# A change to a kernel

A Trainium2 kernel in raw Bass. Each change is traced through the code before it is run; then its result is given, and at the end why.

## The inputs

From the reference program:

~~~python
D_MODEL = 1024
BATCH = 1
SEQ = 512
DEPTH = 1
HEAD_DIM = 64
BLK = 128
NEG_INF = -1e30
SWA_WINDOW = 128
A_Q_HEADS = 4
A_KV_HEADS = 2
A_GROUP = A_Q_HEADS // A_KV_HEADS
A_COLS = (A_Q_HEADS + 2 * A_KV_HEADS) * HEAD_DIM
DILATED_PAIRS = ((128, 1), (512, 4), (2048, 16))
B_N_GROUPS = len(DILATED_PAIRS)
B_HEADS_PER_GROUP = 4
B_HEADS = B_N_GROUPS * B_HEADS_PER_GROUP
B_COLS = 3 * B_HEADS * HEAD_DIM
SEQ_ALIGN = BLK * max(d for _, d in DILATED_PAIRS)
C_HEADS = 8
C_NOPE = 64
C_ROPE = 32
C_V = 64
Q_LORA = 256
KV_LORA = 128
ROPE_THETA = 10000.0
C_COLS = Q_LORA + KV_LORA + C_ROPE
N_IN = A_COLS + B_COLS + C_COLS
D_MIX = A_Q_HEADS * HEAD_DIM + B_HEADS_PER_GROUP * HEAD_DIM + C_HEADS * C_V
N_BUCKETS = 32
MAX_DISTANCE = 2048
N_BIAS_HEADS = A_Q_HEADS + B_HEADS
N_GROUPS = 4
EXPERTS_PER_GROUP = 8
N_EXPERTS = N_GROUPS * EXPERTS_PER_GROUP
TOP_K = 2
D_EXPERT = 256
ROW_BLK = 256
DEEPNORM_ALPHA = (2 * DEPTH) ** 0.25
DEEPNORM_BETA = (8 * DEPTH) ** -0.25
def setup_inputs(seed=0):
    out = dict(first_inputs(seed))
    for name, value in second_inputs(seed + 1).items():
        if name != "x":
            out[name + "_2"] = value
    return out
def setup_inputs(seed=0):
    import zlib
    import numpy as np
    out = dict(_drawn_inputs(seed))
    spreads = {}
    factors = {'sinks': 8.0,
     'rel_bias': 3.714,
     'mla_q_norm': 7.32,
     'mla_kv_norm': 3.995,
     'b_route_group': 4.434,
     'b_route_expert': 3.605,
     'norm_cross_2': 8.0,
     'norm_mem_2': 8.0,
     'norm_ffn_2': 2.768,
     'ev_attn_qk_gain_2': 8.0,
     'ev_mlstm_gain_2': 5.754,
     'od_na_qk_gain_2': 8.0,
     'od_na_rpb_2': 7.076,
     'od_diff_qk_gain_2': 7.369,
     'od_diff_lambda_2': 3.546,
     'od_diff_gain_2': 7.238,
     'ca_qk_gain_2': 8.0}
    for name, (base, spread) in spreads.items():
        noise = np.random.default_rng([zlib.crc32(name.encode()), seed]).standard_normal(out[name].shape)
        drawn = base * np.exp(spread * noise) if base else spread * noise
        out[name] = jnp.asarray(drawn.astype(out[name].dtype))
    for name, factor in factors.items():
        out[name] = (out[name] * factor).astype(out[name].dtype)
    return out
~~~

## The kernel

This version passes the check below. Parts that the changes do not touch are left out, as marked.

~~~python
import math
import numpy as np
import concourse.bass as bass
from concourse import mybir
from contextlib import ExitStack
F32 = mybir.dt.float32
F32R = mybir.dt.float32r
U32 = mybir.dt.uint32
ALU = mybir.AluOpType
ACT = mybir.ActivationFunctionType
AX_X = mybir.AxisListType.X
P = 128
T, D = 512, 1024
NB, KD = T // P, D // P
HD = 64
# ... lines 16 to 21 left out
C_QK = C_NOPE + C_ROPE
# ... lines 23 to 26 left out
N_GROUPS, PER_GROUP = 4, 8
N_EXPERTS, D_EXPERT = N_GROUPS * PER_GROUP, 256
ROWS = 64
N_OVER = (2 * T - 1) // ROWS
N_SLOT_BLOCKS = N_EXPERTS + N_OVER
ALPHA = 2 ** 0.25
GRID_W, NA_ROWS, NA_COLS = 64, 8, 16
# ... lines 34 to 38 left out
MEM = 256
# ... lines 40 to 43 left out
PAD_C = 2 * GRID_W - 1
def constant_tables():
# ... lines 46 to 51 left out
    half = np.eye(GRID_W, dtype=f)[::-1]
# ... lines 53 to 67 left out
    def blocks(a):
# ... lines 69 to 79 left out
    names, parts, at, offs = list(out), [], 0, {}
# ... lines 81 to 98 left out
    nb = T5_BUCKETS // 2
# ... lines 100 to 106 left out
def column_layout():
# ... lines 108 to 113 left out
    at, offs = 0, {}
# ... lines 115 to 121 left out
class Tally:
    def __init__(self, sem, step, marks):
        self.sem, self.step, self.marks, self.n = sem, step, marks, 0
    def up(self, *event):
        self.n += self.step
        if event:
            self.marks[event] = (self.sem, self.n)
        return self.sem, self.step
    def note(self, *event):
        self.marks[event] = (self.sem, self.n)
    def now(self):
        return self.sem, self.n
class Quiet:
    def value_load(self, *_, **__):
        return 1
# ... lines 137 to 142 left out
        self.hi, self.lo = hi, lo
class Banks:
    def __init__(self, tiles):
        self.tiles, self.at = tiles, {}
# ... lines 147 to 151 left out
        before, self.freed[b], self.at[key] = self.freed[b], freed, b
# ... lines 153 to 157 left out
    def of(self, *key):
        return self.tiles[self.at.get(key, 0)]
class Region:
    def __init__(self, nc, at, end):
        self.nc, self.at, self.end, self.top = nc, at, end, at
    def tile(self, name, shape, dt=F32):
        size = (int(np.prod(shape[1:])) * 4 + 31) // 32 * 32
        t = self.nc.alloc_sbuf_tensor_at(name, shape, dt, offset=self.at)
        self.at += size
        assert self.at <= self.end, (name, self.at, self.end)
        self.top = max(self.top, self.at)
        return t
    def rest(self):
        return Region(self.nc, self.at, self.end)
class Lane:
    def __init__(self, tag, tallies, gu, down, gathered, stored, banks):
# ... lines 174 to 181 stand in the diff
    with ctx:
        marks, counting, tallies_all = {}, [True], []
        def sem(name):
            return ctx.enter_context(nc.semaphore(name))
        def landing(name):
            return tally_of(sem(name + "_landed"), 16)
# ... lines 188 to 190 left out
        def after(*event):
            if counting[0]:
                return marks.get(event, (TENSOR.sem, 1))
            return marks[event]
        TENSOR, VECTOR, SCALAR, GPSIMD = (tally_of(sem(n + "_done"), 1) for n in ("pe", "dve", "act", "pool"))
        W_IN = [landing(f"raw{i}") for i in range(N_RAW)]
# ... lines 197 to 203 stand in the diff
        main_banks = [ctx.enter_context(nc.psum_tensor(f"bank{i}", [P, 512], F32)) for i in range(8)]
        banks = Banks(main_banks)
        lanes = []
        for tag in ("first", "over"):
# ... lines 208 to 215 stand in the diff
        over_left = sem("over_left")
        FIRST, OVER = lanes
        lo_end, hi_end = (nc.sbuf_base + 31) // 32 * 32, nc.sbuf_usable_end // 32 * 32
        kept = Region(nc, lo_end, hi_end)
        n_const = max(a + w for a, w in OFF.values())
        n_col = max(a + w for a, w in COL.values())
        const = kept.tile("const", [P, n_const])
        cols = kept.tile("cols", [P, n_col])
# ... lines 224 to 235 stand in the diff
        hT = Halves(kept.tile("hT_hi", [P, KD, T], F32R), kept.tile("hT_lo", [P, KD, T], F32R))
        w_at = kept.at
        raws = [kept.tile(f"raw{i}", [P, RAW]) for i in range(N_RAW)]
        halves = [Halves(kept.tile(f"w_hi{i}", [P, RAW], F32R), kept.tile(f"w_lo{i}", [P, RAW], F32R)) for i in range(2)]
        stage_at = kept.at
        def region(at=None):
            return Region(nc, stage_at if at is None else at, hi_end)
        def con(name):
            a, w = OFF[name]
            return const[:, a:a + w]
# ... lines 246 to 251 left out
        ident = con("ident")
        n_first = OFF["ident"][1]
        def own(e, tally):
            if tally.n:
                e.wait_ge(*tally.now())
            return e
        def take(pe, key, *freed, hold=False, pool=banks):
            tile, before = pool.next(key, freed, hold)
            for event in before:
                pe.wait_ge(*after(*event))
            return tile
        def product(pe, dst, pairs, *event, tally=TENSOR):
            for i, (w, m) in enumerate(pairs):
                ins = pe.matmul(dst, w, m, start=(i == 0), stop=(i == len(pairs) - 1))
            ins.then_inc(*tally.up(*event))
# ... lines 267 to 275 left out
        def meet(e, stage):
            for name in ENGINES:
                e.wait_ge(*after("end", stage, name))
        stream, linear = [], {}
        def plan(stage, *tasks, pooled=False):
            linear[stage] = []
            for t, task in enumerate(tasks):
                kt, width = task["kt"], task["width"]
                nk = kt if kt * width <= RAW else RAW // width
# ... lines 285 to 289 left out
        def task(w, c0, width, outs=None, kt=KD, nb=NB, plain=False):
# ... lines 291 to 294 left out
        def load(sp, i):
# ... lines 296 to 298 left out
            t, k0, nk = p["task"], p["k0"], p["nk"]
            place = raw[:, 0:nk * t["width"]].rearrange("p (k n) -> p k n", k=nk)
            for d, w, c0, n in t["cols"]:
                src = w.rearrange("(k p) n -> p k n", p=P)[:, k0:k0 + nk, c0:c0 + n]
# ... lines 303 to 328 left out
        def tensor_linear(pe, stage, inT):
            for i, t, k0, nk in linear[stage]:
# ... lines 331 to 336 left out
                for o, (form, *at) in enumerate(job["outs"]):
                    for k in range(nk):
                        c, first, last = k0 + k, k0 + k == 0, k0 + k == job["kt"] - 1
                        if form == "tok":
                            tok, at_c = slice(at[0] * P, (at[0] + 1) * P), slice(at[1], at[1] + at[2])
                            ins = product3(pe, accs[o][:, 0:at[2]], (inT.hi[:, c, tok], inT.lo[:, c, tok]),
                                           (whi[:, k, at_c], wlo[:, k, at_c]), first, last)
                        else:
                            at_c = slice(at[0], at[0] + P)
                            ins = product3(pe, accs[o][:, 0:at[1]], (whi[:, k, at_c], wlo[:, k, at_c]),
# ... lines 347 to 370 left out
        def scalar_out(a, stage, t, o, dst, scale=None):
            a.wait_ge(*after(stage, "sum", t, o))
            src = banks.of(stage, t, o)[:, 0:dst.shape[-1]]
# ... lines 374 to 377 left out
        def vector_out(v, stage, t, o, dst, scale=None):
            v.wait_ge(*after(stage, "sum", t, o))
            src = banks.of(stage, t, o)[:, 0:dst.shape[-1]]
# ... lines 381 to 384 left out
        def tensor_turn(pe, stage, kt, src, nb=NB):
# ... lines 386 to 404 left out
                    v.tensor_tensor(lo, bank, hi, ALU.subtract).then_inc(*VECTOR.up(stage, "lo", k))
                else:
                    v.scalar_tensor_tensor(lo, bank, gain(k), hi, ALU.mult, ALU.subtract).then_inc(*VECTOR.up(stage, "lo", k))
# ... lines 408 to 469 left out
        def scalar_stack(a, stage, heads, hi, gain=None):
# ... lines 471 to 478 left out
                v.scalar_tensor_tensor(low, banks.of(stage, "turned", h)[HD:, :], 1.0 if gain is None else gain[HD:, :],
                                       low.bitcast(F32), ALU.mult, ALU.subtract).then_inc(*VECTOR.up(stage, "lo", h))
        def vector_stack_keys(v, stage, heads, hi, lo, gain=None):
            for h in heads:
                v.wait_ge(*after(stage, "hi", h))
                v.scalar_tensor_tensor(lo(h), banks.of(stage, "turned", h)[:, :], 1.0 if gain is None else gain,
                                       hi(h).bitcast(F32), ALU.mult, ALU.subtract).then_inc(*VECTOR.up(stage, "lo", h))
# ... lines 486 to 558 left out
        def vector_biased(v, z, i, biases, init=-3e38):
            nmax, _, spare = z.stats(i)
            tile, at, first = z.prob(i), 0, init
            if i >= len(z.probs):
                v.wait_ge(*after(z.stage, "t", i - len(z.probs), z.chunks(i - len(z.probs))[-1][0]))
            for s, (bias, (n, _)) in enumerate(zip(biases, z.jobs[i]["scores"])):
# ... lines 565 to 569 left out
                first = spare
# ... lines 571 to 600 left out
        def gpsimd_skew(g, stage, scr, loads, tiles):
            for i, (h, width, c0) in enumerate(loads):
                if i >= 2:
                    g.wait_ge(*after(stage, "flipped", i - 2))
                src = bass.AP(scr.tensor, h * scr.shape[1] + c0, [[1, P], [1, width]])
# ... lines 606 to 672 left out
        def sync_start(sp):
            sp.dma_start(x[:, :, :], I["x"].rearrange("(b p) d -> p b d", p=P)).then_inc(*X_IN.up("x in"))
            for i in range(first_of_second):
                load(sp, i)
        def gpsimd_start(g):
            g.dma_start(const[:, 0:n_first], I["tables"][:, 0:n_first]).then_inc(*CONST0.up("ident in"))
            g.dma_start(const[:, n_first:], I["tables"][:, n_first:]).then_inc(*CONST1.up("const in"))
            g.dma_start(cols[:, :], I["columns"]).then_inc(*COLS_IN.up("cols in"))
            g.dma_start(rows[:, :], I["rows"].to_broadcast([P, N_ROW])).then_inc(*ROWS_IN.up("rows in"))
# ... lines 682 to 689 left out
        mem = region()
        biasA = mem.tile("biasA", [P, A_HEADS, 256])
        tmp = mem.rest()
        hot = tmp.tile("hot", [N_BUCKETS + 1, 4 * NREL])
        tab = tmp.tile("tab", [N_BUCKETS + 1, BIAS_HEADS])
        vecs = tmp.tile("vecs", [4, 4, NREL])
        skewA = [tmp.tile(f"skewA{i}", [P, 512]) for i in range(2)]
        scr = nc.dram_tensor("bias_vectors", (BIAS_HEADS, NREL), F32, kind="Internal").ap()
        loadsA = [(h, 256, 256) for h in range(A_HEADS)]
        qA = mem.tile("qA", [P, 2, T])
        kA = mem.tile("kA", [P, T])
        vA = mem.tile("vA", [P, NB, 128])
# ... lines 702 to 707 left out
        for n in range(NB):
            k0 = max(n - 1, 0)
            for h in range(A_HEADS):
                lo = HD * (h // 2)
                q = qA[lo:lo + HD, h % 2, n * P:(n + 1) * P]
                jobs.append(dict(scores=[((n + 1 - k0) * P, [(q, kA[lo:lo + HD, k0 * P:(n + 1) * P])])],
                                 v=[vA[:, b, lo:lo + HD] for b in range(k0, n + 1)], place=(h * HD, HD)))
        attA = Attention("A", jobs, probA, turnedA, A_HEADS, stA)
        def gpsimd_a(g):
            g.dma_start(hot[:, :], I["hot"]).then_inc(*HOT_IN.up("hot in"))
            g.dma_start(tab[0:N_BUCKETS, :], I["rel_bias"]).then_inc(*TAB_IN.up("tab in"))
            g.wait_ge(*after("vecs", 3, 512))
            g.dma_start(scr.rearrange("(c h) u -> h c u", c=4), vecs[:, :, :]).then_inc(*VEC_OUT.up("vecs out"))
            g.wait_ge(*after("vecs out"))
            gpsimd_skew(g, "bA", scr, loadsA, skewA)
            end("bA", "pool")
        def tensor_a(pe):
            pe.wait_ge(*after("x in"))
            pe.wait_ge(*after("ident in"))
# ... lines 727 to 738 left out
            pe.wait_ge(*after("x", "lo", KD - 1))
# ... lines 740 to 799 left out
        mem = region()
# ... lines 801 to 871 left out
        mem = region()
# ... lines 873 to 898 left out
        def tensor_c(pe):
            tensor_linear(pe, "C", hT)
            pe.wait_ge(*after("C", "lat", NB - 1, 1))
            for k in range(3):
                bank = take(pe, ("C", "turned", k), ("C", "latT", k))
                for b in range(NB):
                    ins = pe.transpose(bank[:, b * P:(b + 1) * P], lat[:, b, k * P:(k + 1) * P], ident)
# ... lines 906 to 910 left out
            for b in range(NB):
# ... lines 912 to 919 left out
                for side, src in enumerate((q_tok[b % 2], k_tok[b % 2])):
                    for h0 in (0, 4):
                        bank = take(pe, ("C", "head", b, side, h0), ("C", "headT", b, side, h0))
                        for h in range(4):
                            ins = pe.transpose(bank[0:C_QK, h * P:(h + 1) * P], src[:, h0 + h, :], ident)
# ... lines 925 to 1023 left out
        mem = region()
# ... lines 1025 to 1029 left out
        def gpsimd_o(g):
# ... lines 1031 to 1034 left out
            g.dma_start(gb1[:, :, :].rearrange("p a d -> p (a d)"), LN[:, 0:2 * D].to_broadcast([P, 2 * D])).then_inc(*GB_IN.up("gb1"))
        def tensor_o(pe):
            tensor_turn(pe, "yO", KD, y_block)
            pe.wait_ge(*after("yO", "lo", KD - 1))
            tensor_linear(pe, "O", hT)
# ... lines 1040 to 1045 left out
        def vector_o(v):
            vector_turn(v, "yO", KD, hT)
            def empty(v, t, o):
                half = slice(t * 512, (t + 1) * 512)
                v.wait_ge(*after("O", "sum", t, o))
                v.scalar_tensor_tensor(r1[:, o, half], x[:, o, half], ALPHA, banks.of("O", t, o)[:, :], ALU.mult, ALU.add,
                                       accum_out=sums1[:, o, t:t + 1]).then_inc(*VECTOR.up("O", "out", t, o))
            vector_linear(v, "O", empty)
            v.wait_ge(*after("gb1"))
# ... lines 1055 to 1066 stand in the diff
        em = mem.tile("em", [P, NB, NG, PER_GROUP])
        picked = mem.tile("picked", [P, 2, NB, NE])
        grp = mem.tile("grp", [P, NB, NG])
        eg = mem.tile("eg", [P, NB, NG])
        cand = mem.tile("cand", [P, NB, NE])
# ... lines 1072 to 1074 left out
        both = mem.tile("both", [P, NB, NE])
        per_e = mem.tile("per_e", [P, 6, NE])
        pair = mem.tile("pair", [P, NE, NE])
# ... lines 1078 to 1129 stand in the diff
            pe.wait_ge(*after("wr lo"))
            pe.wait_ge(*after("route", "lo", KD - 1))
            for b in range(NB):
                bank = take(pe, ("route", b), ("lg", b))
                blk = slice(b * P, (b + 1) * P)
                for k in range(KD):
                    ins = product3(pe, bank[:, 0:NG + NE], (hT.hi[:, k, blk], hT.lo[:, k, blk]),
                                   (wr.hi[:, k, :], wr.lo[:, k, :]), k == 0, k == KD - 1)
                ins.then_inc(*TENSOR.up("route", "sum", b))
            rank = take(pe, ("rank",), ("ranked",))
            total = take(pe, ("total",), ("counted",))
            pe.wait_ge(*after("both"))
            for b in range(NB):
# ... lines 1143 to 1152 stand in the diff
            scalar_turn(a, "route", KD, hT)
            a.wait_ge(*after("wr in"))
            a.copy(wr.hi[:, :, :], wr_raw[:, :, :]).then_inc(*SCALAR.up("wr hi"))
# ... lines 1156 to 1162 left out
        def vector_pick(v, dst, vals, n, best):
# ... lines 1164 to 1166 left out
            own(v, VECTOR).tensor_scalar(c, c, -1e4, 1e4, ALU.mult, ALU.add).then_inc(*VECTOR.up())
            own(v, VECTOR).tensor_tensor(c, c, iota[:, 0:n].unsqueeze(1).to_broadcast([P, NB, n]), ALU.add).then_inc(*VECTOR.up())
            own(v, VECTOR).tensor_reduce(least[:, :], c, AX_X, ALU.min).then_inc(*VECTOR.up())
# ... lines 1170 to 1176 stand in the diff
                            ALU.subtract).then_inc(*VECTOR.up("wr lo"))
            bias = rows[:, ROW_LAYOUT["b_group"][0]:ROW_LAYOUT["b_group"][0] + NG + NE]
            for b in range(NB):
                v.wait_ge(*after("route", "sum", b))
                v.tensor_tensor(lg[:, b, :], banks.of("route", b)[:, 0:NG + NE], bias, ALU.add).then_inc(*VECTOR.up("lg", b))
            vector_pick(v, grp[:, :, :], lg[:, :, 0:NG], NG, top[:, 0, :])
            own(v, VECTOR).tensor_tensor(eg[:, :, :], lg[:, :, 0:NG], last(top[:, 0, :], NG), ALU.subtract).then_inc(*VECTOR.up("eg"))
# ... lines 1184 to 1187 left out
            v.tensor_tensor(em[:, :, :, :], lg[:, :, NG:].rearrange("p b (g e) -> p b g e", g=NG),
                            grp[:, :, :].unsqueeze(3).to_broadcast(wide), ALU.mult).then_inc(*VECTOR.up())
            own(v, VECTOR).tensor_scalar(grp[:, :, :], grp[:, :, :], -1.0, -NEG, ALU.add, ALU.mult).then_inc(*VECTOR.up())
            own(v, VECTOR).tensor_tensor(em[:, :, :, :], em[:, :, :, :],
                                         grp[:, :, :].unsqueeze(3).to_broadcast(wide), ALU.add).then_inc(*VECTOR.up())
# ... lines 1193 to 1221 left out
            own(v, VECTOR).tensor_scalar(over_e[:, :], over_f[:, :], float(NE - 1), None, ALU.min).then_inc(*VECTOR.up())
            v.tensor_copy(over_n[:, :], last_row[:, NE - 1:NE]).then_inc(*VECTOR.up("over"))
            v.tensor_scalar(home, iota, float(ROWS), None, ALU.mult).then_inc(*VECTOR.up())
            v.tensor_scalar(away, first_row, float(ROWS), float((NE - 1) * ROWS), ALU.mult, ALU.add).then_inc(*VECTOR.up())
            own(v, VECTOR).tensor_tensor(away, away, home, ALU.subtract).then_inc(*VECTOR.up())
            ranks = banks.of("rank")[:, 0:NB * NE].rearrange("p (b e) -> p b e", b=NB)
            c = cand[:, :, :]
            own(v, VECTOR).tensor_scalar(c, ranks, float(ROWS), None, ALU.is_ge).then_inc(*VECTOR.up())
            own(v, VECTOR).tensor_tensor(c, c, away.unsqueeze(1).to_broadcast([P, NB, NE]), ALU.mult).then_inc(*VECTOR.up())
            own(v, VECTOR).tensor_tensor(c, c, ranks, ALU.add).then_inc(*VECTOR.up("ranked"))
            own(v, VECTOR).tensor_tensor(c, c, home.unsqueeze(1).to_broadcast([P, NB, NE]), ALU.add).then_inc(*VECTOR.up())
            for i in range(2):
# ... lines 1234 to 1288 stand in the diff
        def tensor_experts(pe, z):
# ... lines 1290 to 1350 stand in the diff
            for t in (z.T, z.V, z.S):
                e.wait_ge(*after(z.tag, "end", t.sem.name))
        def end_lane(z, t):
# ... lines 1354 to 1360 stand in the diff
            with pe.If(used != 0):
                meet_lane(pe, FIRST)
                tensor_experts(pe, OVER)
                end_lane(OVER, OVER.T)
                meet_lane(pe, OVER)
# ... lines 1366 to 1379 left out
        def vector_moe(v):
# ... lines 1381 to 1384 left out
            with v.If(used != 0):
                meet_lane(v, FIRST)
                vector_experts(v, OVER)
                end_lane(OVER, OVER.V)
                meet_lane(v, OVER)
            v.nop().then_inc(over_left, 1)
# ... lines 1391 to 1411 stand in the diff
        mem = region()
        r2 = mem.tile("r2", [P, NB, D])
        rows0 = mem.tile("rows0", [P, NB, D])
# ... lines 1415 to 1417 left out
        def gpsimd_combine(g):
            g.dma_start(gb2[:, :, :].rearrange("p a d -> p (a d)"), LN[:, 2 * D:4 * D].to_broadcast([P, 2 * D])).then_inc(
                *GB_IN.up("gb2"))
            for b in range(NB):
                for c in range(2):
                    i = c * NB + b
                    g.indirect_dma_start((rows0 if c else y)[:, b, :], None, y_dram,
                                         bass.IndirectOffsetOnAxis(dest[:, i:i + 1], 0)).then_inc(*PICK[i].up("picked", i))
# ... lines 1426 to 1463 left out
        mem = region()
# ... lines 1465 to 1567 left out
        mem = region()
# ... lines 1569 to 1888 left out
        FFN = [Ffn(l) for l in range(2)]
# ... lines 1890 to 2104 left out
        mem = region()
# ... lines 2106 to 2313 left out
        for tally in tallies_all:
# ... lines 2315 to 2335 left out
def arrange(inputs):
# ... lines 2337 to 2356 left out
    columns = np.concatenate([parts[k] for k in offs], 1)
    rows = np.concatenate([a["sinks"].ravel(), a["b_route_group"].ravel(), a["b_route_expert"].ravel(),
                           a["ev_gate_bias_2"].ravel(), a["ev_attn_qk_gain_2"].ravel(),
# ... lines 2360 to 2372 stand in the diff
    }
    for l in range(2):
# ... lines 2375 to 2388 left out
~~~

## The check

Each version is built for the chip and then run in the instruction-level simulator with its race detector on. The run must end, and the outputs must be finite and agree with the reference within bounds. A version can fail by a data race, a semaphore race, a deadlock, NaN or inf, wrong values, a read of memory that it has not written, or a refusal by the build. The simulator fills memory that was never written with NaN and refuses most reads of bytes that still belong to an earlier tile.

## Change 1, to the kernel above

~~~diff
--- before.py
+++ after.py
@@ -174,8 +174,7 @@
         self.tag, (self.T, self.V, self.S, self.G) = tag, tallies
         self.gu, self.down, self.gathered, self.stored, self.banks = gu, down, gathered, stored, banks
 RAW, N_RAW = 2048, 2
-N_GU = N_DOWN = 4
-N_XG, AHEAD, N_YO = 5, 4, 3
+N_RING, N_XG, N_YO = 5, 3, 3
 KV = "k"
 def build(nc, I, OFF, COL, out):
     ctx = ExitStack()
@@ -197,7 +196,7 @@
         X_IN, CONST0, CONST1, COLS_IN, ROWS_IN = (landing(n) for n in ("x", "const0", "const1", "cols", "rows"))
         HOT_IN, TAB_IN, VEC_OUT, GB_IN, MEM_IN = (landing(n) for n in ("hot", "tab", "vecs", "gb", "mem"))
         SKEW = [landing(f"skew{i}") for i in range(2)]
-        WR_IN, X_OUT, CLEAR, LIST_IN, REST = (landing(n) for n in ("w_route", "tokens", "cleared", "listed", "rest"))
+        WR_IN = landing("w_route")
         SCATTER = [landing(f"scattered{i}") for i in range(8)]
         PICK = [landing(f"picked{i}") for i in range(8)]
         OUT = landing("out")
@@ -208,8 +207,8 @@
             tallies = (TENSOR, VECTOR, SCALAR, GPSIMD)
             if lanes:
                 tallies = [tally_of(sem(f"over_{n}_done"), 1) for n in ("pe", "dve", "act", "pool")]
-            lanes.append(Lane(tag, tallies, [landing(f"{tag}_gate_up{i}") for i in range(N_GU)],
-                              [landing(f"{tag}_down{i}") for i in range(N_DOWN)],
+            lanes.append(Lane(tag, tallies, [landing(f"{tag}_gate_up{i}") for i in range(N_RING)],
+                              [landing(f"{tag}_down{i}") for i in range(N_RING)],
                               [landing(f"{tag}_xg{i}") for i in range(N_XG)],
                               [landing(f"{tag}_yo{i}") for i in range(N_YO)],
                               Banks(main_banks) if lanes else banks))
@@ -224,12 +223,12 @@
         rows = kept.tile("rows", [P, N_ROW])
         ones = kept.tile("ones", [P, P])
         x = kept.tile("x", [P, NB, D])
+        y_at = kept.at
         y = kept.tile("y", [P, NB, D])
         gate = kept.tile("gate", [P, 2, NB])
         dest = kept.tile("dest", [P, 2 * NB], U32)
         over_e = kept.tile("over_e", [P, N_OVER], U32)
         over_n = kept.tile("over_n", [P, 1], U32)
-        token_u = kept.tile("token_u", [ROWS, N_SLOT_BLOCKS], U32)
         root = kept.tile("root", [P, 2, 48])
         gates_of = kept.tile("gates_of", [P, NB, 16])
         hT_at = kept.at
@@ -1055,12 +1054,27 @@
             vector_norm(v, "n1", r1, sums1[:, :, :], stage1[:, 0:NB], stage1[:, NB:2 * NB], gb1[:, 0, :], gb1[:, 1, :])
             end("O", "dve")
         NE, NG = N_EXPERTS, N_GROUPS
-        x_dram = nc.dram_tensor("tokens", (T, D), F32, kind="Internal").ap()
-        token_of = nc.dram_tensor("token_of_row", (N_SLOT_BLOCKS * ROWS, 1), F32, kind="Internal").ap()
-        y_dram = nc.dram_tensor("expert_rows", (N_SLOT_BLOCKS * ROWS, D), F32, kind="Internal").ap()
+        x_dram = nc.dram_tensor("rows_in", (N_SLOT_BLOCKS * ROWS, D), F32, kind="Internal").ap()
+        y_dram = nc.dram_tensor("rows_out", (N_SLOT_BLOCKS * ROWS, D), F32, kind="Internal").ap()
+        GU, DOWN = KD * 2 * D_EXPERT, 2 * D
         mem = region(w_at)
-        gu_tiles = [mem.tile(f"gate_up{i}", [P, KD * 2 * D_EXPERT]) for i in range(N_GU)]
-        down_tiles = [mem.tile(f"down{i}", [P, 2 * D]) for i in range(N_DOWN)]
+        ring_at = [w_at + i * (GU + DOWN) * 4 for i in range(N_RING)]
+        gu_raw = [region(at).tile(f"gate_up{i}", [P, GU]) for i, at in enumerate(ring_at)]
+        gu_lo = [region(at).tile(f"gate_up_lo{i}", [P, GU], F32R) for i, at in enumerate(ring_at)]
+        down_tiles = [region(at + GU * 4).tile(f"down{i}", [P, DOWN]) for i, at in enumerate(ring_at)]
+        mem = region(hT_at)
+        xg = [mem.tile(f"xg{i}", [ROWS, D]) for i in range(N_XG)]
+        xgT = [mem.tile(f"xgT{i}", [P, KD, 2, ROWS], F32R) for i in range(2)]
+        gsum = mem.tile("gsum", [ROWS, 2 * D_EXPERT])
+        hid = mem.tile("hid", [ROWS, D_EXPERT])
+        hidT = [mem.tile(f"hidT{i}", [P, 2 * ROWS]) for i in range(2)]
+        gu_hi = [mem.tile("gate_up_hi0", [P, GU // 2], F32R)]
+        assert mem.at <= w_at
+        gu_hi.append(region(ring_at[-1] + (GU + DOWN) * 4).tile("gate_up_hi1", [P, GU // 2], F32R))
+        mem = region(y_at)
+        yo = [mem.tile(f"yo{i}", [ROWS, D]) for i in range(N_YO)]
+        gu_low = mem.tile("gu_low", [ROWS, 2 * D_EXPERT])
+        mem = region(y_at)
         wr_raw = mem.tile("wr_raw", [P, KD, NG + NE])
         wr = Halves(mem.tile("wr_hi", [P, KD, NG + NE], F32R), mem.tile("wr_lo", [P, KD, NG + NE], F32R))
         lg = mem.tile("lg", [P, NB, NG + NE])
@@ -1078,52 +1092,57 @@
         over = mem.tile("over", [P, N_OVER, NE])
         over_f = mem.tile("over_f", [P, N_OVER])
         dest_f = mem.tile("dest_f", [P, 2, NB])
-        zrow = mem.tile("zrow", [N_SLOT_BLOCKS, ROWS])
-        back = mem.tile("back", [N_SLOT_BLOCKS, ROWS])
+        assert mem.at <= y_at + NB * D * 4
         iota = con("iota")
-        def expert_source(w, e):
-            return w[e].rearrange("o (k p) n -> p (o k) n", p=P)
-        def sync_expert(sp, lane, j, e):
-            gu = gu_tiles[j % N_GU].rearrange("p (k n) -> p k n", k=KD)
-            down = down_tiles[j % N_DOWN].rearrange("p (k n) -> p k n", k=2)
-            if j - N_GU >= lane.blocks[0]:
-                sp.wait_ge(*after(lane.tag, "gu read", j - N_GU))
-            sp.dma_start(gu[:, :, 0:D_EXPERT], expert_source(I["w_gate"], e)).then_inc(*lane.gu[j % N_GU].up())
-            sp.dma_start(gu[:, :, D_EXPERT:], expert_source(I["w_up"], e)).then_inc(*lane.gu[j % N_GU].up(lane.tag, "gu in", j))
-            if j - N_GU >= lane.blocks[0]:
-                sp.wait_ge(*after(lane.tag, "down read", j - N_GU))
-            sp.dma_start(down, expert_source(I["w_down"], e)).then_inc(*lane.down[j % N_DOWN].up(lane.tag, "down in", j))
+        def sync_gate_up(sp, z, j, e):
+            for h in range(2):
+                c = slice(h * GU // 2, (h + 1) * GU // 2)
+                src = I["w_experts"][e, h].rearrange("o p n -> p (o n)")
+                sp.dma_start(gu_raw[j % N_RING][:, c], src).then_inc(*z.gu[j % N_RING].up(z.tag, "gu in", j, h))
+        def sync_down(sp, z, j, e):
+            src = I["w_experts"][e, 2].rearrange("o p n -> p (o n)")
+            sp.dma_start(down_tiles[j % N_RING][:, :], src).then_inc(*z.down[j % N_RING].up(z.tag, "down in", j))
+        def sync_rows(sp, z, j):
+            if j - N_XG >= z.blocks[0]:
+                sp.wait_ge(*after(z.tag, "xg read", j - N_XG))
+            sp.dma_start(xg[j % N_XG][:, :], x_dram[j * ROWS:(j + 1) * ROWS, :]).then_inc(*z.gathered[j % N_XG].up(z.tag, "gathered", j))
+        def sync_experts(sp, z, expert):
+            for j in z.blocks:
+                more = j + N_RING <= z.blocks[-1]
+                e = expert(j + N_RING) if more else None
+                if more:
+                    sp.wait_ge(*after(z.tag, "gu read", j, 1))
+                    sync_gate_up(sp, z, j + N_RING, e)
+                    sp.wait_ge(*after(z.tag, "down read", j))
+                    sync_down(sp, z, j + N_RING, e)
+                if j + N_XG <= z.blocks[-1]:
+                    sync_rows(sp, z, j + N_XG)
+                for half in range(2):
+                    sp.wait_ge(*after(z.tag, "yo", j, half))
+                sp.dma_start(y_dram[j * ROWS:(j + 1) * ROWS, :], yo[j % N_YO][:, :]).then_inc(
+                    *z.stored[j % N_YO].up(z.tag, "stored", j))
+            for i in range(N_YO):
+                sp.wait_ge(*z.stored[i].now())
         def sync_route(sp):
-            meet(sp, "O")
+            sp.wait_ge(*after("yO", "turned", KD - 1))
             sp.dma_start(wr_raw[:, :, :], I["w_route"].rearrange("(k p) n -> p k n", p=P)).then_inc(*WR_IN.up("wr in"))
-            for j in range(NE):
-                sync_expert(sp, FIRST, j, slice(j, j + 1))
+            sp.wait_ge(*after("end", "O", "pe"))
+            for j in range(N_RING):
+                if j == 2:
+                    meet(sp, "O")
+                sync_gate_up(sp, FIRST, j, slice(j, j + 1))
+                sync_down(sp, FIRST, j, slice(j, j + 1))
+            for i in range(2 * NB):
+                sp.wait_ge(*after("scattered", i))
+            for j in range(N_XG):
+                sync_rows(sp, FIRST, j)
         def gpsimd_route(g):
             end("O", "pool")
-            meet(g, "O")
-            g.dma_start(x_dram.rearrange("(b p) d -> p b d", p=P), x[:, :, :]).then_inc(*X_OUT.up("x out"))
-            g.wait_ge(*after("zrow"))
-            g.dma_start(token_of.rearrange("(b p) o -> b (p o)", p=ROWS), zrow[:, :]).then_inc(*CLEAR.up("cleared"))
-            rest = y_dram[NE * ROWS:, :]
-            for r0 in range(0, N_OVER * ROWS, T):
-                nb = min(NB, (N_OVER * ROWS - r0) // P)
-                g.dma_start(rest[r0:r0 + nb * P, :].rearrange("(b p) d -> p b d", p=P), x[:, 0:nb, :]).then_inc(*REST.up())
-                left = min(T, N_OVER * ROWS - r0) - nb * P
-                if left:
-                    g.dma_start(rest[r0 + nb * P:r0 + nb * P + left, :], x[0:left, 0, :]).then_inc(*REST.up())
-            REST.note("rest out")
-            g.wait_ge(*after("cleared"))
             g.wait_ge(*after("dest"))
             for i in range(2 * NB):
-                g.indirect_dma_start(token_of, bass.IndirectOffsetOnAxis(dest[:, i:i + 1], 0),
-                                     con("token")[:, i % NB:i % NB + 1], None).then_inc(*SCATTER[i].up("scattered", i))
-            for i in range(2 * NB):
-                g.wait_ge(*after("scattered", i))
-            g.dma_start(back[:, :], token_of.rearrange("(b p) o -> b (p o)", p=ROWS)).then_inc(*LIST_IN.up("listed"))
+                g.indirect_dma_start(x_dram, bass.IndirectOffsetOnAxis(dest[:, i:i + 1], 0),
+                                     x[:, i % NB, :], None).then_inc(*SCATTER[i].up("scattered", i))
             end("route", "pool")
-            g.wait_ge(*after("tokens"))
-            g.wait_ge(*after("x out"))
-            g.wait_ge(*after("rest out"))
         def tensor_route(pe):
             meet(pe, "O")
             tensor_turn(pe, "route", KD, x_block)
@@ -1143,10 +1162,6 @@
                 product(pe, rank[:, b * NE:(b + 1) * NE],
                         [(con("before"), both[:, b, :])] + [(ones[:, :], both[:, m, :]) for m in range(b)], "rank", b)
             product(pe, total[:, 0:NE], [(ones[:, :], both[:, m, :]) for m in range(NB)], "total")
-            bank = take(pe, ("list",), ("tokens",))
-            pe.wait_ge(*after("listed"))
-            pe.transpose(bank[0:ROWS, 0:N_SLOT_BLOCKS], back[:, :],
-                         ident[0:N_SLOT_BLOCKS, 0:N_SLOT_BLOCKS]).then_inc(*TENSOR.up("list"))
             end("route", "pe")
         def scalar_route(a):
             meet(a, "O")
@@ -1170,7 +1185,6 @@
             own(v, VECTOR).tensor_tensor(dst, c, last(least[:, :], n), ALU.is_equal).then_inc(*VECTOR.up())
         def vector_route(v):
             meet(v, "O")
-            v.memset(zrow[:, :], 0.0).then_inc(*VECTOR.up("zrow"))
             vector_turn(v, "route", KD, hT)
             v.wait_ge(*after("wr hi"))
             v.tensor_tensor(wr.lo[:, :, :], wr_raw[:, :, :], wr.hi[:, :, :].bitcast(F32),
@@ -1234,55 +1248,39 @@
                 own(v, VECTOR).tensor_tensor(both[:, :, :], c, picked[:, i], ALU.mult).then_inc(*VECTOR.up())
                 own(v, VECTOR).tensor_reduce(dest_f[:, i, :], both[:, :, :], AX_X, ALU.add).then_inc(*VECTOR.up())
             own(v, VECTOR).tensor_copy(dest[:, :], dest_f[:, :, :].rearrange("p c b -> p (c b)")).then_inc(*VECTOR.up("dest"))
-            v.wait_ge(*after("list"))
-            v.tensor_copy(token_u[:, :], banks.of("list")[0:ROWS, 0:N_SLOT_BLOCKS]).then_inc(*VECTOR.up("tokens"))
             end("route", "dve")
-        mem = region(hT_at)
-        xg = [mem.tile(f"xg{i}", [ROWS, D]) for i in range(3)]
-        xgT = [mem.tile(f"xgT{i}", [P, KD * ROWS]) for i in range(2)]
-        yo = [mem.tile(f"yo{i}", [ROWS, D]) for i in range(N_YO)]
-        sg = mem.tile("sg", [ROWS, D_EXPERT])
-        hid = [mem.tile(f"hid{i}", [ROWS, D_EXPERT]) for i in range(2)]
-        hidT = [mem.tile(f"hidT{i}", [P, 2 * ROWS]) for i in range(2)]
-        assert mem.at <= w_at
-        mem = Region(nc, w_at + 24 * 4096, hi_end)
-        mem.at += (12 * 1024)
-        xg += [mem.tile(f"xg{i}", [ROWS, D]) for i in range(3, N_XG)]
-        def gather(g, z, j):
-            if j - N_XG >= z.blocks[0]:
-                g.wait_ge(*after(z.tag, "xg read", j - N_XG))
-            g.indirect_dma_start(xg[j % N_XG][:, :], None, x_dram, bass.IndirectOffsetOnAxis(token_u[:, j:j + 1], 0)).then_inc(
-                *z.gathered[j % N_XG].up(z.tag, "gathered", j))
-        def gpsimd_experts(g, z):
-            for j in z.blocks[0:AHEAD]:
-                gather(g, z, j)
-            for j in z.blocks:
-                if j + AHEAD <= z.blocks[-1]:
-                    gather(g, z, j + AHEAD)
-                if j > z.blocks[0]:
-                    gpsimd_store(g, z, j - 1)
-            gpsimd_store(g, z, z.blocks[-1])
-            for i in range(N_YO):
-                g.wait_ge(*z.stored[i].now())
-        def gpsimd_store(g, z, j):
-            g.wait_ge(*after(z.tag, "yo", j, 0))
-            g.wait_ge(*after(z.tag, "yo", j, 1))
-            g.dma_start(y_dram[j * ROWS:(j + 1) * ROWS, :], yo[j % N_YO][:, :]).then_inc(*z.stored[j % N_YO].up(z.tag, "stored", j))
-        def tensor_rows(pe, z, j, name, src, n, *ready):
-            bank = take(pe, (z.tag, name, j), (z.tag, name + "T", j), pool=z.banks)
-            pe.wait_ge(*after(z.tag, *ready))
-            for k in range(n):
-                ins = pe.transpose(bank[:, k * ROWS:(k + 1) * ROWS], src[:, k * P:(k + 1) * P], ident[0:ROWS, 0:ROWS])
-            ins.then_inc(*z.T.up(z.tag, name, j))
         def tensor_xg(pe, z, j):
-            tensor_rows(pe, z, j, "xg read", xg[j % N_XG], KD, "gathered", j)
+            bank = take(pe, (z.tag, "xg", j), (z.tag, "xg lo", j), pool=z.banks)
+            pe.wait_ge(*after(z.tag, "gathered", j))
+            for k in range(KD):
+                ins = pe.transpose(bank[:, k * ROWS:(k + 1) * ROWS], xg[j % N_XG][:, k * P:(k + 1) * P], ident[0:ROWS, 0:ROWS])
+            ins.then_inc(*z.T.up(z.tag, "xg read", j))
+        def tensor_hid(pe, z, j):
+            bank = take(pe, (z.tag, "hid", j), (z.tag, "hidT", j), pool=z.banks)
+            pe.wait_ge(*after(z.tag, "hid", j))
+            for k in range(2):
+                ins = pe.transpose(bank[:, k * ROWS:(k + 1) * ROWS], hid[:, k * P:(k + 1) * P], ident[0:ROWS, 0:ROWS])
+            ins.then_inc(*z.T.up(z.tag, "hid read", j))
+        def tensor_gate_up(pe, z, j):
+            bank = take(pe, (z.tag, "gu", j), (z.tag, "gsum", j), pool=z.banks)
+            pe.wait_ge(*after(z.tag, "xg lo", j))
+            nk = KD // 2
+            for h in range(2):
+                pe.wait_ge(*after(z.tag, "gu lo", j, h))
+                lo = gu_lo[j % N_RING][:, h * GU // 2:(h + 1) * GU // 2].rearrange("p (k n) -> p k n", k=nk)
+                hi = gu_hi[h][:, :].rearrange("p (k n) -> p k n", k=nk)
+                for k in range(nk):
+                    rows_of = xgT[j % 2][:, h * nk + k].rearrange("p a r -> p (a r)")
+                    pe.matmul(bank[:, :], rows_of, hi[:, k, :], start=(h + k == 0), stop=False)
+                    ins = pe.matmul(bank[:, :], rows_of, lo[:, k, :], start=False, stop=(h == 1 and k == nk - 1))
+                ins.then_inc(*z.T.up(z.tag, "gu read", j, h))
         def tensor_down(pe, z, j):
-            w = down_tiles[j % N_DOWN].rearrange("p (k n) -> p k n", k=2)
+            w = down_tiles[j % N_RING].rearrange("p (k n) -> p k n", k=2)
             for half in range(2):
                 c = slice(half * 512, (half + 1) * 512)
                 bank = take(pe, (z.tag, "y", j, half), (z.tag, "yo", j, half), pool=z.banks)
                 pe.wait_ge(*after(z.tag, "down in", j))
-                pe.wait_ge(*after(z.tag, "hid readT", j))
+                pe.wait_ge(*after(z.tag, "hidT", j))
                 product(pe, bank[0:ROWS, :], [(hidT[j % 2][:, k * ROWS:(k + 1) * ROWS], w[:, k, c]) for k in range(2)],
                         z.tag, "y", j, half, tally=z.T)
             z.T.note(z.tag, "down read", j)
@@ -1290,61 +1288,87 @@
             first, end_ = z.blocks[0], z.blocks[-1]
             tensor_xg(pe, z, first)
             for j in z.blocks:
-                w = gu_tiles[j % N_GU].rearrange("p (k n) -> p k n", k=KD)
-                bank = take(pe, (z.tag, "gu", j), (z.tag, "hid", j), pool=z.banks)
-                pe.wait_ge(*after(z.tag, "gu in", j))
-                pe.wait_ge(*after(z.tag, "xg readT", j))
-                product(pe, bank[0:ROWS, :], [(xgT[j % 2][:, k * ROWS:(k + 1) * ROWS], w[:, k, :]) for k in range(KD)],
-                        z.tag, "gu read", j, tally=z.T)
+                tensor_gate_up(pe, z, j)
                 if j < end_:
                     tensor_xg(pe, z, j + 1)
                 if j > first:
                     tensor_down(pe, z, j - 1)
-                tensor_rows(pe, z, j, "hid read", hid[j % 2], 2, "hid", j)
+                tensor_hid(pe, z, j)
             tensor_down(pe, z, end_)
+        def scalar_halves(a, z, j):
+            for h in range(2):
+                a.wait_ge(*after(z.tag, "gu in", j, h))
+                if j > z.blocks[0]:
+                    a.wait_ge(*after(z.tag, "gu read", j - 1, h))
+                a.copy(gu_hi[h][:, :], gu_raw[j % N_RING][:, h * GU // 2:(h + 1) * GU // 2]).then_inc(*z.S.up(z.tag, "gu hi", j, h))
+        def vector_halves(v, z, j):
+            for h in range(2):
+                c = slice(h * GU // 2, (h + 1) * GU // 2)
+                v.wait_ge(*after(z.tag, "gu hi", j, h))
+                v.tensor_tensor(gu_lo[j % N_RING][:, c], gu_raw[j % N_RING][:, c], gu_hi[h][:, :].bitcast(F32),
+                                ALU.subtract).then_inc(*z.V.up(z.tag, "gu lo", j, h))
+        def rows_turned(z, j):
+            return z.banks.of(z.tag, "xg", j)[:, :].rearrange("p (k r) -> p k r", k=KD)
         def scalar_experts(a, z):
             first, end_ = z.blocks[0], z.blocks[-1]
             def turned(j):
                 a.wait_ge(*after(z.tag, "xg read", j))
                 if j - 2 >= first:
-                    a.wait_ge(*after(z.tag, "gu read", j - 2))
-                a.copy(xgT[j % 2][:, :], z.banks.of(z.tag, "xg read", j)[:, :]).then_inc(*z.S.up(z.tag, "xg readT", j))
+                    a.wait_ge(*after(z.tag, "gu read", j - 2, 1))
+                a.copy(xgT[j % 2][:, :, 0, :], rows_turned(z, j)).then_inc(*z.S.up(z.tag, "xg hi", j))
             def rows_out(j):
                 a.wait_ge(*after(z.tag, "y", j, 0))
                 if j - N_YO >= first:
                     a.wait_ge(*after(z.tag, "stored", j - N_YO))
                 a.copy(yo[j % N_YO][:, 0:512], z.banks.of(z.tag, "y", j, 0)[0:ROWS, :]).then_inc(*z.S.up(z.tag, "yo", j, 0))
+            scalar_halves(a, z, first)
             turned(first)
             for j in z.blocks:
-                a.wait_ge(*after(z.tag, "gu read", j))
+                a.wait_ge(*after(z.tag, "gu read", j, 1))
                 if j > first:
-                    a.wait_ge(*after(z.tag, "hid", j - 1))
-                a.activation(sg[:, :], z.banks.of(z.tag, "gu", j)[0:ROWS, 0:D_EXPERT], ACT.Silu).then_inc(*z.S.up(z.tag, "sg", j))
+                    a.wait_ge(*after(z.tag, "gsum", j - 1))
+                a.copy(gu_low[:, :], z.banks.of(z.tag, "gu", j)[ROWS:, :]).then_inc(*z.S.up(z.tag, "gu low", j))
                 if j < end_:
+                    scalar_halves(a, z, j + 1)
                     turned(j + 1)
+                a.wait_ge(*after(z.tag, "gsum", j))
+                gate_of = gsum[:, 0:D_EXPERT]
+                a.activation(gate_of, gate_of, ACT.Silu).then_inc(*z.S.up(z.tag, "silu", j))
                 if j > first:
                     rows_out(j - 1)
+                a.wait_ge(*after(z.tag, "hid read", j))
+                if j - 2 >= first:
+                    a.wait_ge(*after(z.tag, "y", j - 2, 1))
+                a.copy(hidT[j % 2][:, :], z.banks.of(z.tag, "hid", j)[:, 0:2 * ROWS]).then_inc(*z.S.up(z.tag, "hidT", j))
             rows_out(end_)
         def vector_experts(v, z):
             first, end_ = z.blocks[0], z.blocks[-1]
+            def turned(j):
+                v.wait_ge(*after(z.tag, "xg hi", j))
+                if j - 2 >= first:
+                    v.wait_ge(*after(z.tag, "gu read", j - 2, 1))
+                v.tensor_tensor(xgT[j % 2][:, :, 1, :], rows_turned(z, j), xgT[j % 2][:, :, 0, :].bitcast(F32),
+                                ALU.subtract).then_inc(*z.V.up(z.tag, "xg lo", j))
             def rows_out(j):
                 v.wait_ge(*after(z.tag, "y", j, 1))
                 if j - N_YO >= first:
                     v.wait_ge(*after(z.tag, "stored", j - N_YO))
                 v.tensor_copy(yo[j % N_YO][:, 512:], z.banks.of(z.tag, "y", j, 1)[0:ROWS, :]).then_inc(*z.V.up(z.tag, "yo", j, 1))
+            vector_halves(v, z, first)
+            turned(first)
             for j in z.blocks:
-                v.wait_ge(*after(z.tag, "sg", j))
-                if j - 2 >= first:
-                    v.wait_ge(*after(z.tag, "hid read", j - 2))
-                v.tensor_tensor(hid[j % 2][:, :], sg[:, :], z.banks.of(z.tag, "gu", j)[0:ROWS, D_EXPERT:],
-                                ALU.mult).then_inc(*z.V.up(z.tag, "hid", j))
+                v.wait_ge(*after(z.tag, "gu low", j))
+                bank = z.banks.of(z.tag, "gu", j)
+                own(v, z.V).tensor_tensor(gsum[:, :], bank[0:ROWS, :], gu_low[:, :], ALU.add).then_inc(*z.V.up(z.tag, "gsum", j))
+                if j < end_:
+                    vector_halves(v, z, j + 1)
+                    turned(j + 1)
+                v.wait_ge(*after(z.tag, "silu", j))
+                if j > first:
+                    v.wait_ge(*after(z.tag, "hid read", j - 1))
+                v.tensor_tensor(hid[:, :], gsum[:, 0:D_EXPERT], gsum[:, D_EXPERT:], ALU.mult).then_inc(*z.V.up(z.tag, "hid", j))
                 if j > first:
                     rows_out(j - 1)
-                v.wait_ge(*after(z.tag, "hid read", j))
-                if j - 2 >= first:
-                    v.wait_ge(*after(z.tag, "y", j - 2, 1))
-                v.tensor_copy(hidT[j % 2][:, :], z.banks.of(z.tag, "hid read", j)[:, 0:2 * ROWS]).then_inc(
-                    *z.V.up(z.tag, "hid readT", j))
             rows_out(end_)
         FIRST.blocks, OVER.blocks = list(range(NE)), list(range(NE, N_SLOT_BLOCKS))
         def meet_lane(e, z):
@@ -1354,7 +1378,6 @@
             t.note(z.tag, "end", t.sem.name)
         def tensor_moe(pe):
             meet(pe, "route")
-            pe.wait_ge(*after("tokens"))
             tensor_experts(pe, FIRST)
             end_lane(FIRST, TENSOR)
             used = pe.value_load(over_n[0:1, 0:1], min_val=0, max_val=N_OVER)
@@ -1391,21 +1414,25 @@
             v.wait_ge(over_left, 5)
         def gpsimd_moe(g):
             meet(g, "route")
-            gpsimd_experts(g, FIRST)
             used = g.value_load(over_n[0:1, 0:1], min_val=0, max_val=N_OVER)
             with g.If(used != 0):
-                meet_lane(g, FIRST)
-                gpsimd_experts(g, OVER)
                 meet_lane(g, OVER)
             g.nop().then_inc(over_left, 1)
             g.wait_ge(over_left, 5)
         def sync_moe(sp):
+            sync_experts(sp, FIRST, lambda j: slice(j, j + 1))
             meet_lane(sp, FIRST)
             used = sp.value_load(over_n[0:1, 0:1], min_val=0, max_val=N_OVER)
             with sp.If(used != 0):
-                for j in OVER.blocks:
-                    e = sp.value_load(over_e[0:1, j - NE:j - NE + 1], min_val=0, max_val=NE - 1)
-                    sync_expert(sp, OVER, j, bass.DynSlice(e, 1))
+                def expert(j):
+                    return bass.DynSlice(sp.value_load(over_e[0:1, j - NE:j - NE + 1], min_val=0, max_val=NE - 1), 1)
+                for j in OVER.blocks[0:N_RING]:
+                    e = expert(j)
+                    sync_gate_up(sp, OVER, j, e)
+                    sync_down(sp, OVER, j, e)
+                for j in OVER.blocks[0:N_XG]:
+                    sync_rows(sp, OVER, j)
+                sync_experts(sp, OVER, expert)
                 meet_lane(sp, OVER)
             sp.nop().then_inc(over_left, 1)
             sp.wait_ge(over_left, 5)
@@ -2360,13 +2387,17 @@
                            a["od_diff_lambda_2"].ravel()])[None]
     tables, toffs, hot, hot2 = constant_tables()
     pad = PAD_C - (2 * NA_COLS - 1)
+    n_e = a["w_expert_gate"].shape[1]
+    gate_up = np.concatenate([a["w_expert_gate"][0], a["w_expert_up"][0]], 2).reshape(n_e, 2, KD // 2, P, -1)
+    down = a["w_expert_down"][0].reshape(n_e, 1, 2, P, -1)
+    experts = np.concatenate([w.transpose(0, 1, 3, 2, 4).reshape(n_e, -1, P, RAW) for w in (gate_up, down)], 1)
     m = {
         "tables": tables, "hot": hot, "hot2": hot2, "columns": columns, "rows": rows,
         "ln_rows": np.concatenate([a[k].ravel() for k in ("ln1_g", "ln1_b", "ln2_g", "ln2_b")])[None],
         "x": a["x"][0], "w_in": a["w_in"][0], "w_out": a["w_out"][0], "rel_bias": a["rel_bias"],
         "w_uq": a["w_uq"][0], "w_ukv": a["w_ukv"][0],
         "w_route": np.concatenate([a["w_route_group"][0], a["w_route_expert"][0].transpose(1, 0, 2).reshape(D, -1)], 1),
-        "w_gate": a["w_expert_gate"][0], "w_up": a["w_expert_up"][0], "w_down": a["w_expert_down"][0],
+        "w_experts": experts,
         "mem": a["mem_2"][0], "t5": a["t5_table_2"], "rpb": np.pad(a["od_na_rpb_2"][0], ((0, 0), (0, 0), (pad // 2, pad // 2))),
         "ev_w_in": a["ev_w_in_2"][0], "ev_w_out": a["ev_w_out_2"][0],
         "od_w_in": a["od_w_in_2"][0], "od_w_out": a["od_w_out_2"][0],
~~~

### Trace

1. The hunks, in the diff's order.
 - Constants: `N_RING, N_XG, N_YO = 5, 3, 3` replace the old depths.
 - Semaphores: X_OUT, CLEAR, LIST_IN and REST go; the lane landings are resized.
 - SBUF: `y_at` is added and `token_u` is dropped.
 - DRAM: `x_dram` becomes `rows_in`, 47·64 rows; `token_of` goes; `y_dram` is renamed.
 - Expert tiles: a ring of raw/low weight aliases, `gu_hi`, `xg`, `xgT`, `gsum`, `hid`, `hidT`. `yo`, `gu_low` and the route tiles move onto y.
 - Sync: expert loads, row loads and stores.
 - GpSimd route: scatters x rows; the clears and list read go.
 - PE, Scalar and Vector experts: float32r hi/lo products with 128 output rows.
 - Sync and GpSimd MoE parts and the host packing of `w_experts`.

2. Space at hT. `xg` takes 3·4096 = 12288 bytes, and `xgT` 2·(8·2·64·4) = 8192, giving 20480. `gsum` 2048 gives 22528, `hid` 1024 gives 23552, `hidT` 2·512 gives 24576, and `gu_hi0` 8192 gives 32768. hT is two tiles of 8·512·4 = 16384, so `assert mem.at <= w_at` holds with equality.

3. Space above `w_at`. GU = 8·512 = 4096 and DOWN = 2048, so a slot is 24576 bytes; five make 122880, and `gu_hi1` ends at 131072. The old end of `xg` was 98304 + 12288 + 8192 = 118784. Growth is 12288 bytes. The widths of `const` and `cols` are left out, so the total cannot be formed. On y, `yo` 12288 plus `gu_low` 2048 is 14336, under 16384. The visible route tiles come to about 13.5 KB; three lines of tiles are left out.

4. Do the early weight loads hit stage O? Raws and halves occupy `w_at` to +49152, exactly slots 0 and 1. Loads 0 and 1 wait for `end O pe`, after PE read the last halves, whose making read the raws. Slot 2 begins at `stage_at`, where r1 lives, and `if j == 2: meet(sp, "O")` covers it. `wr_raw` lands on y after `("yO", "turned", KD - 1)`, the last transpose that reads y. These close.

5. Ring reuse for j = 0, 1, 31. Scalar copies raw half h to `gu_hi[h]` after `gu in`, and for j > 0 after `("gu read", j-1, h)`. Vector overwrites the raw bytes with the low part after `gu hi`. PE waits for `gu lo`. Sync refills slot j%5 with j+5 only after `("gu read", j, 1)`, PE's last matmul on it, and `down read`. At j = 26 it loads 31; at 27 there is no more. Each use is held by an increment on the reader itself.

6. `gsum` and `gu_low`. Block j's copy waits for `gsum` j-1, its last reader. The add waits for `gu low`, plus `own`, which covers Vector's preceding `hid` read of `gsum`. Silu waits for `gsum`; the multiply waits for `silu`. Scalar and Vector read the gu bank one after the other, and PE retakes it after `gsum`. In `xgT`, the low part waits for `xg hi`, and PE for `xg lo`. The add has one PSUM input, which the Trainium skill's PSUM page allows for Vector. No unordered pair appears.

7. Could the pipeline lock? At j, PE runs gate/up j, turns xg j+1, does down j-1, then turns hid j. Scalar does low j, halves j+1, turned j+1, silu j, output j-1, hidT j. Vector does gsum j, halves and turned j+1, hid j, output j-1. Apart from their weight loads, Scalar's halves j+1 need only PE's gate/up j. `hid` j needs hid read j-1, which PE issued in the previous block, and down j-1 needs hidT j-1 from Scalar's previous block. Sync's store of j needs outputs produced during block j+1, whose weights and rows are already in the ring, with depths 5 and 3. No cycle.

8. Who writes `x_dram` before it is read? Formerly it held T = 512 rows, all written by `g.dma_start(x_dram..., x)`, and every slot of `token_of` was cleared to 0 first, so an unfilled slot gathered token 0. Now the tensor has 47·64 = 3008 rows. The only writes are the eight scatters:
 `g.indirect_dma_start(x_dram, bass.IndirectOffsetOnAxis(dest[:, i:i + 1], 0), x[:, i % NB, :], None)`.
 Each writes 128 rows, so 8·128 = 1024 rows at most are written.

9. Which rows are read? `sync_rows` reads `x_dram[j * ROWS:(j + 1) * ROWS, :]`, all 64 rows, for j = 0 to 31: 2048 rows on the always-run path. At most 1024 of them can have been written, whatever `dest` holds. At least 1024 rows were never written. The wait on the eight `scattered` events orders the read after the scatters but adds no rows. The whole of `gpsimd_route` is printed, and it has no clear. The tensor is created in this stage as Internal, so no host data fills it, and no printed line uses it earlier.

10. Is the unused row harmless? Expert e with, say, 30 tokens fills rows 64e to 64e+29; rows 64e+30 onward come from unwritten DRAM. The check fills them with NaN. Unless that read is refused, the DMA carries them to `xg`, and PE transposes the full 64 rows. The Trainium skill's TensorE page describes a PE transpose as a product with identity in a transpose mode; if NaN is multiplied out, it spreads over the block, and if it is passed through, it stays in a column that only feeds unused outputs. Even in the kinder case Scalar, Vector and the y store would carry NaN, if no read of it is refused. The picks may avoid it, but the unwritten bytes are already consumed.

11. `y_dram`. The filling of rows from NE·ROWS went with REST. If OVER is skipped, those rows stay unwritten, yet `dest` then names only rows below 2048. For named rows this is harmless. The end is ordered: Sync waits for `stored` before its `over_left` increment, and GpSimd waits for 5.

12. Weighing. Waits, aliases and pipeline order close where printed; the total space stays open. The fault met first on every schedule and input is the first row load: an expert block not exactly filled reads DRAM rows nobody wrote, and at least 1024 such rows exist. The clear of `token_of` that protected against this is removed with no counterpart. The forecast is a refusal for a never-written read; the same cause could instead be reported as NaN on the way.

Verdict before the run: it reads memory that it has not written, or goes out of bounds (chance of passing: 13 in 100).

### Result

The version failed with a semaphore race.

~~~text
SemaphoreRace: Activation (I-19434) waits for semaphore $136 first_gate_up0_landed >= 16, which can be met by SP (I-22809) (incremented it to 16) and also by SP (I-22810) (incremented it to 32): on hardware the wait may pass after either.
~~~

## Trying a fix

The message says that Activation's wait for `first_gate_up0_landed >= 16` can be met by either of two SP loads, whose increments take the count to 16 and to 32. `sync_gate_up` issues both halves of slot 0 on `z.gu[0]`, 16 each. `scalar_halves` waits for `("gu in", 0, 0)`, count 16, with the second load possibly in flight. Some engines' increments from each load can add up to 16 while half 0 is incomplete. The change split the wait by half but kept one semaphore per slot; the old code waited for both loads. The repair can wait for the pair's full count, 32 at first use. Waiting for `("gu in", j, 1)` does that without another 10 semaphores. `down`, `gathered` and `stored` have one DMA per use of a slot, so they lack this slip.

~~~diff
--- before.py
+++ after.py
@@ -1298,5 +1298,5 @@
         def scalar_halves(a, z, j):
             for h in range(2):
-                a.wait_ge(*after(z.tag, "gu in", j, h))
+                a.wait_ge(*after(z.tag, "gu in", j, 1))
                 if j > z.blocks[0]:
                     a.wait_ge(*after(z.tag, "gu read", j - 1, h))
~~~

Both copies now wait for both loads. The next pair on that slot starts only after `gu read` of j, which follows these copies, so no later increment can meet the wait. No deadlock is added, since neither load of a pair waits for a copy of it. The large remaining risk is the unwritten part of `x_dram` named in steps 8 to 10, which the first fault may have hidden. The space total of step 3 is evidently accepted by the build. Chance of passing: 42 in 100.

The patched version produced NaN or inf.

~~~text
NonfiniteError: rows_in has 34816 nan elements, 53.125%
~~~

### A second try, on top of the first

The first fault is gone, since the race report no longer appears, and another that it hid now shows: the one of steps 8 to 10. 34816 elements at 53.125% make a read of 65536, one 64-row block of `rows_in`. With 1024 columns, 34 of its rows are NaN and 30 were scattered. The change dropped the old clear of `token_of` and gave `x_dram` 3008 rows, while the eight scatters write at most 1024. Every row needs finite bytes before the scatters, from which `sync_rows` is ordered. The final `x` of stage O can supply them, as an unused row feeds no named output. The fill of `y_dram` above NE·ROWS was dropped too, leaving the source of the picks partly unwritten when OVER is skipped, so it returns in the same loop.

~~~diff
--- before.py
+++ after.py
@@ -197,5 +197,5 @@
         HOT_IN, TAB_IN, VEC_OUT, GB_IN, MEM_IN = (landing(n) for n in ("hot", "tab", "vecs", "gb", "mem"))
         SKEW = [landing(f"skew{i}") for i in range(2)]
-        WR_IN = landing("w_route")
+        WR_IN, REST = landing("w_route"), landing("rest")
         SCATTER = [landing(f"scattered{i}") for i in range(8)]
         PICK = [landing(f"picked{i}") for i in range(8)]
@@ -1139,4 +1139,14 @@
         def gpsimd_route(g):
             end("O", "pool")
+            meet(g, "O")
+            for dst, n in ((x_dram, N_SLOT_BLOCKS * ROWS), (y_dram[NE * ROWS:, :], N_OVER * ROWS)):
+                for r0 in range(0, n, T):
+                    nb = min(NB, (n - r0) // P)
+                    g.dma_start(dst[r0:r0 + nb * P, :].rearrange("(b p) d -> p b d", p=P), x[:, 0:nb, :]).then_inc(*REST.up())
+                    left = min(T, n - r0) - nb * P
+                    if left:
+                        g.dma_start(dst[r0 + nb * P:r0 + nb * P + left, :], x[0:left, 0, :]).then_inc(*REST.up())
+            REST.note("rest out")
+            g.wait_ge(*after("rest out"))
             g.wait_ge(*after("dest"))
             for i in range(2 * NB):
~~~

Seven DMAs cover 3008 rows and three cover 960, so `REST` reaches 160, and the one wait takes that full count. The scatters are issued after it, and SP waits for them before any row load or store, so reads and OVER stores are ordered as well. `meet` puts the fill after the last write of `x`. One semaphore and no SBUF are added. What remains is a fault further on in the experts, or a bound on the values. Chance of passing: 72 in 100.

The patched version passed the check.

The run confirms both patches together; it was not made on a chip. Half 0's copy now waits for half 1, so their overlap is given up, and the scatters wait for the `y_dram` fill as well. No run tested that fill alone, and by step 11 no named row needs it. That `meet` puts the fill after the last write of `x` rests on `vector_norm`, whose body is left out. On a chip an unwritten row of `x_dram` holds whatever the DRAM held. Whether it could reach a named row turns on the transpose question of step 10, which no run settled. "Every row needs finite bytes before the scatters" is too wide: only rows that are loaded and not scattered need the fill, and those from row 2048 on are loaded only if OVER runs.

## Why change 1 failed

By the Trainium skill's DMA page, when DMAs in flight share a semaphore, a later one's increments can fill an earlier one's count. A chip is exposed too: Scalar could copy bytes that have not landed. Before, PE waited for gate and up together. Second rule: a whole-block load needs every row written, by data or by a fill. Before, the cleared `token_of` pointed unused slots at the written row 0.

The trace in hindsight. Step 5 went wrong. It wrote that Scalar copies raw half h "after `gu in`" and tested only slot reuse; it assumed that a mark per half meant a wait that proves that half. It never computed the values behind the marks, 16 and 32 on one semaphore.

Step 12's claim that waits close is false with it; step 6's "No unordered pair appears" holds only for the tiles and banks that step names. Steps 8 and 9 hold: 3008 rows, at most 1024 written, 2048 read. The first try's run shows unwritten rows in one loaded block and the form of the report, NaN found in `rows_in`. So the verdict named a real fault, but step 12's claim that it is the one met first is false: the run reported the weight wait, which guards work on every schedule as well. The patched version needed both repairs.

To carry over. When a load is split into parts with a wait for each part, write down the semaphore value behind every mark: a wait for less than the count that the semaphore has once every DMA then in flight on it is complete does not prove that any one of them is complete.
